# A change to a kernel

A Trainium2 kernel in raw Bass. Each change is traced through the code before it is run; then its result is given, and at the end why.

## The inputs

From the reference program:

~~~python
D_MODEL = 1024
BATCH = 1
SEQ = 1024
DEPTH = 1
DEC_BATCH = 8
DEC_SEQ = 16
PAST_LEN = 512
CHUNK = 64
RET_HEADS = 4
RET_DK = 128
RET_DV = 128
ROPE_BASE = 10000.0
ATT_HEADS = 4
ATT_HEAD_DIM = 128
IDX_HEADS = 8
IDX_DIM = 64
TOPK_MAX = 256
Q_BLOCK = 128
NUM_BUCKETS = 32
MAX_DISTANCE = 128
N_GROUPS = 4
EXPERTS_PER_GROUP = 8
N_EXPERTS = N_GROUPS * EXPERTS_PER_GROUP
TOP_E = 2
D_EXPERT = 256
ROW_BLOCK = 128
EPS = 1e-6
NEG_INF = -1e30
RET_WIDTH = RET_HEADS * RET_DV
ATT_WIDTH = ATT_HEADS * ATT_HEAD_DIM
MIX_WIDTH = RET_WIDTH + ATT_WIDTH
PROJ_SIZES = (RET_HEADS * RET_DK, RET_HEADS * RET_DK, RET_WIDTH, RET_WIDTH, ATT_WIDTH, ATT_WIDTH, ATT_WIDTH, IDX_HEADS * IDX_DIM, IDX_DIM, IDX_HEADS)
N_PROJ = 2 * RET_HEADS * RET_DK + 2 * RET_WIDTH + 3 * ATT_WIDTH + IDX_HEADS * IDX_DIM + IDX_DIM + IDX_HEADS
kernel_name = 'hybrid_retention_dsa_hmoe_stream'
_drawn_inputs = setup_inputs
def setup_inputs(seed: int = 0) -> dict:
    key = jax.random.key(seed)
    ks = jax.random.split(key, 20)
    f32 = jnp.float32
    def nrm(k, shape, scale):
        return jax.random.normal(k, shape, f32) * scale
    return {
        'x_prompt': nrm(ks[0], (BATCH, SEQ, D_MODEL), 1.0),
        'x_sample': nrm(ks[1], (DEC_BATCH, DEC_SEQ, D_MODEL), 1.0),
        'cache_attn_k': nrm(ks[2], (DEPTH, DEC_BATCH, PAST_LEN, ATT_HEADS, ATT_HEAD_DIM), 1.0),
        'cache_attn_v': nrm(ks[3], (DEPTH, DEC_BATCH, PAST_LEN, ATT_HEADS, ATT_HEAD_DIM), 1.0),
        'cache_idx_k': nrm(ks[4], (DEPTH, DEC_BATCH, PAST_LEN, IDX_DIM), 1.0),
        'state_ret': nrm(ks[5], (DEPTH, DEC_BATCH, RET_HEADS, RET_DK, RET_DV), 1.0),
        'rel_bias': nrm(ks[6], (NUM_BUCKETS, ATT_HEADS), 0.1),
        'g_mix': 1.0 + nrm(ks[7], (DEPTH, D_MODEL), 0.01),
        'w_in': nrm(ks[8], (DEPTH, D_MODEL, N_PROJ), D_MODEL ** -0.5),
        'g_ret': 1.0 + nrm(ks[9], (DEPTH, RET_WIDTH), 0.01),
        'w_out': nrm(ks[10], (DEPTH, MIX_WIDTH, D_MODEL), MIX_WIDTH ** -0.5),
        'g_ffn': 1.0 + nrm(ks[11], (DEPTH, D_MODEL), 0.01),
        'w_group': nrm(ks[12], (DEPTH, D_MODEL, N_GROUPS), D_MODEL ** -0.5),
        'b_group': nrm(ks[13], (DEPTH, N_GROUPS), 0.01),
        'w_expert_router': nrm(ks[14], (DEPTH, D_MODEL, N_GROUPS, EXPERTS_PER_GROUP), D_MODEL ** -0.5),
        'b_expert_router': nrm(ks[15], (DEPTH, N_GROUPS, EXPERTS_PER_GROUP), 0.01),
        'w_gate': nrm(ks[16], (DEPTH, N_EXPERTS, D_MODEL, D_EXPERT), D_MODEL ** -0.5),
        'w_up': nrm(ks[17], (DEPTH, N_EXPERTS, D_MODEL, D_EXPERT), D_MODEL ** -0.5),
        'w_down': nrm(ks[18], (DEPTH, N_EXPERTS, D_EXPERT, D_MODEL), D_EXPERT ** -0.5),
        'g_final': 1.0 + nrm(ks[19], (D_MODEL,), 0.01),
    }
def setup_inputs(seed=0):
    import zlib
    import numpy as np
    out = dict(_drawn_inputs(seed))
    spreads = {}
    factors = {'rel_bias': 4.443,
     'b_group': 5.485,
     'b_expert_router': 11.05,
     'g_final': 181.986,
     'g_ret': 4.652,
     'g_ffn': 2.695}
    for name, (base, spread) in spreads.items():
        noise = np.random.default_rng([zlib.crc32(name.encode()), seed]).standard_normal(out[name].shape)
        drawn = base * np.exp(spread * noise) if base else spread * noise
        out[name] = __import__('jax').numpy.asarray(drawn.astype(out[name].dtype))
    for name, factor in factors.items():
        out[name] = (out[name] * factor).astype(out[name].dtype)
    return out
~~~

## The kernel

This version passes the check below. Parts that the changes do not touch are left out, as marked.

~~~python
import math
from contextlib import ExitStack
import numpy as np
import concourse.bass as bass
from concourse import mybir
F32 = mybir.dt.float32
I32 = mybir.dt.int32
F32R = mybir.dt.float32r
ALU = mybir.AluOpType
ACT = mybir.ActivationFunctionType
AX = mybir.AxisListType.X
P = 128
D = 1024
KD = D // P
SEQ, NB, NS, PAST = 1024, 8, 16, 512
TP = SEQ // P
T = TP + 1
NTOK = T * P
RH = AH = 4
IH, ID = 8, 64
# ... lines 21 to 29 left out
BUCKETS, MAXDIST = 32, 128
COL = dict(rq=0, rk=512, rv=1024, rg=1536, aq=2048, ak=2560, av=3072, iq=3584, ik=4096, iw=4160)
# ... lines 32 to 37 left out
BY_DVE, BY_ACT = (0, 1, 2), (3, 4, 5, 6)
# ... lines 39 to 96 left out
CONST, CAT = const_table()
LATE = CAT["before"][0]
# ... lines 99 to 101 left out
def build(nc, i_, o_):
    ctx = ExitStack()
    with ctx:
# ... lines 105 to 107 left out
        def bank(n, start=0, width=512):
            return psum[:, 512 * n + start:512 * n + start + width]
# ... lines 110 to 112 left out
        def place(at, words, pattern=None, dtype=F32, **kw):
            places.append(at)
            a = nc.alloc_sbuf_tensor_at(f"place{len(places)}", [P, words], dtype, offset=arena_at + 4 * at, align_bytes=4)[:, :]
            return a.rearrange(pattern, **kw) if pattern else a
        def take(words, pattern=None, **kw):
            top[0] += words
            return place(top[0] - words, words, pattern, **kw)
        def take_rounded(words, pattern=None, **kw):
            return take(words, pattern, dtype=F32R, **kw)
        def back_to(mark):
            assert top[0] <= WORDS, top[0]
            top[0] = mark
        cst = take(LATE)
        def C(name):
            start, end = CAT[name]
            return cst[:, start:end] if start < LATE else cst_late[:, start - LATE:end - LATE]
        ident = C("ident")
# ... lines 130 to 132 left out
        iw = take(T * IH, "p (t h) -> p t h", t=T)
# ... lines 134 to 139 left out
        mark_h = top[0] = -(-top[0] // 8) * 8
        hT = take(KD * NTOK, "p (k n) -> p k n", k=KD)
# ... lines 142 to 144 left out
        hT_hi = take_rounded(KD * NTOK, "p (k n) -> p k n", k=KD)
        hT_lo = place(mark_h, KD * NTOK, "p (k n) -> p k n", F32R, k=KD)
        mark_hi = top[0]
        top[0] = mark_mix
        iq_zero = take(IH * 4 * P, "p (h b c) -> p h b c", h=IH, b=4)
# ... lines 150 to 156 stand in the diff
        w_idx = take(KD * 648, "p (k n) -> p k n", k=KD)
# ... lines 158 to 164 stand in the diff
        pair_at = top[0] - (NSC - 1) * IH * P
        ik_hi, ik_lo = (take_rounded(SEQ) for _ in range(2))
        iq_low = [take_rounded(3 * P, "p (j c) -> p j c", j=3) for _ in range(2)]
        ikT_s = take(P)
        idx_cache = take(16 * P, "p (s b c) -> p s b c", s=4, b=4)
        ik_rows = take(T * 72, "p (t c) -> p t c", t=T)
        ssq, rstd = take(T), take(T)
        onehot = take(384)
        rel_sb = take(AH)
        bias_vec = take(384)
        first_reached = [place(pair_at + j * IH * P, n // 4).bitcast(mybir.dt.uint8) for j, n in enumerate(SCORES[:-1])]
# ... lines 176 to 179 left out
        assert top[0] <= mark
# ... lines 181 to 195 left out
        w4_first = place(mark_mix + 4 * NTOK, KD * 384, "p (k n) -> p k n", k=KD)
# ... lines 197 to 286 left out
        consts_in = sem("consts_in")
        x_landed = [sem(f"x_landed{n}") for n in range(3)]
        w_idx_in, small_in = sem("w_idx_in"), sem("small_in")
        ssq_done, ms_done, rstd_done, h_done, tr_done, hT_done = (sem(n) for n in ("ssq_done", "ms_done", "rstd_done", "h_done", "tr_done", "hT_done"))
        proj1_done, proj1_read = sem("proj1_done"), sem("proj1_read")
# ... lines 292 to 294 left out
        idx_out = sem("idx_out")
        idx_done, relu_done, acc_done = sem("idx_done"), sem("relu_done"), sem("acc_done")
        dve = sem("dve")
        low_done, hi_done, lo_done = sem("low_done"), sem("hi_done"), sem("lo_done")
# ... lines 299 to 309 left out
        w_in = i_["w_in"][0].rearrange("(p k) n -> p k n", k=KD)
        x_p = i_["x_prompt"].rearrange("a s d -> (a s) d")
        x_s = i_["x_sample"].rearrange("b s d -> (b s) d")
        def x_tile(t):
            return x_p[t * P:(t + 1) * P, :] if t < TP else x_s
        bias_dram = nc.dram_tensor("bias_vectors", (AH, P, 3 * P), F32).ap()
        passes = [(j, h) for j in range(NSC - 2, -1, -1) for h in range(IH)]
        for h in range(IH):
# ... lines 318 to 320 left out
        BIG = 2.0 ** 100
        ATT = P ** -0.5
        ORDER = [0, 1, 2, 3, TP, 4, 5, 6, 7]
# ... lines 324 to 329 stand in the diff
            return b + 1 if b < TP else 5
        def groups_before(i):
            return sum(GROUPS[:i])
        def logit_banks(b, start=0, width=None):
            return bank(3 if b == TP else 2 * (b % 2), start, width or P * key_tiles(b))
# ... lines 335 to 378 left out
        h2_out = [sem(f"h2_out{n}") for n in range(2)]
        (wo_ps, x1_done, h2_done, h2tr_ps, h2T_done, rt_ps, rt_done) = (sem(n) for n in (
            "wo_ps", "x1_done", "h2_done", "h2tr_ps", "h2T_done", "rt_ps", "rt_done"))
# ... lines 382 to 406 stand in the diff
                for m, n in enumerate(("rq", "rk", "rv", "rg")):
                    c0 = COL[n] + h * P
                    sp.dma_start(w_raw[:, :, m * P:(m + 1) * P], w_in[:, :, c0:c0 + P]).then_inc(w_raw_in, 16)
            def load_attention_weights(h, to):
# ... lines 411 to 416 stand in the diff
            sp.dma_start(bias_dram, bias_vec[0:AH, :].unsqueeze(1).broadcast_to([AH, P, 3 * P])).then_inc(bias_out, 16)
            sp.wait_ge(acc_done, len(passes))
            sp.wait_ge(idx_out, 32)
            sp.wait_ge(bias_out, 16)
            def load_head_tables(h):
                sp.dma_start(head_c[h % 2], i_["head_tables"][:, h * HEAD_W:(h + 1) * HEAD_W]).then_inc(head_in[h % 2], 16)
                sp.dma_start(head_g[h % 2], i_["g_ret"][0:1, h * P:(h + 1) * P].partition_broadcast(P).rearrange("p a n -> p (a n)")).then_inc(head_in[h % 2], 16)
            sp.wait_ge(search_done, 1)
            sp.dma_start(rot_cos, i_["rot_cos"]).then_inc(rot_in, 16)
            sp.dma_start(rot_sin, i_["rot_sin"]).then_inc(rot_in, 16)
            load_head_tables(0)
            load_head_tables(1)
            sp.dma_start(s_old, i_["state_ret"][0, :, 0].rearrange("b k v -> k b v")).then_inc(s_old_in, 16)
# ... lines 430 to 432 left out
            for h in range(RH):
# ... lines 434 to 438 left out
                sp.wait_ge(state_done, TP * (h + 1))
                sp.dma_start(o_["ret_p"][0, 0, h], state[(T * (h % 2) + TP - 1) % 2]).then_inc(state_out, 16)
# ... lines 441 to 443 left out
                if h + 1 < RH:
                    sp.dma_start(s_old, i_["state_ret"][0, :, h + 1].rearrange("b k v -> k b v")).then_inc(s_old_in, 16)
# ... lines 446 to 449 left out
            def load_cached(h, i):
                name, b = ("cache_attn_k", i) if i < NB else ("cache_attn_v", i - NB)
                last = (2 * NB * h + i) - RING
                if last >= 0:
# ... lines 454 to 458 left out
                    else:
                        sp.wait_ge(ov_ps, T * used + ORDER.index(TP) + 1)
                sp.dma_start(cache_ring[i % RING], i_[name][0, b, :, h].rearrange("(s p) c -> p s c", p=P)).then_inc(cache_in[i % RING], 16)
            sp.wait_ge(ret_done, 1)
            for h in range(AH):
# ... lines 464 to 470 left out
                for kv, m in (("k", 0), ("v", 1)):
                    sp.dma_start(o_[f"new_{kv}_p"][0, 0, :, h].rearrange("(t p) c -> p t c", p=P), akv[:, 0:TP, m * P:(m + 1) * P]).then_inc(kv_out, 16)
                    sp.dma_start(o_[f"new_{kv}_s"][0, :, :, h].rearrange("b s c -> (b s) c"), akv[:, TP, m * P:(m + 1) * P]).then_inc(kv_out, 16)
# ... lines 474 to 478 left out
                if h + 1 == AH:
                    sp.wait_ge(pj_done, 12 * AH)
                    sp.dma_start(w_out, i_["w_out"][0].rearrange("(c p) n -> p c n", p=P)).then_inc(w_out_in, 16)
                    sp.dma_start(g_ffn, i_["g_ffn"][0:1, :].partition_broadcast(P).rearrange("p a n -> p (a n)")).then_inc(w_out_in, 16)
# ... lines 483 to 486 left out
            sp.dma_start(x1[:, 0:3, :], i_["x_prompt"][0, 0:3 * P, :].rearrange("(t p) d -> p t d", p=P)).then_inc(x_landed[0], 16)
            sp.dma_start(w_route[:, :, 0:NG], i_["w_group"][0].rearrange("(p k) n -> p k n", k=KD)).then_inc(route_in, 16)
            sp.dma_start(w_route[:, :, NG:], i_["w_expert_router"][0].rearrange("(p k) g e -> p k (g e)", k=KD)).then_inc(route_in, 16)
            sp.dma_start(cst_late, i_["const"][:, LATE:]).then_inc(route_in, 16)
            sp.dma_start(b_route[:, 0:NG], i_["b_group"][0:1, :].partition_broadcast(P).rearrange("p a n -> p (a n)")).then_inc(route_in, 16)
            sp.dma_start(b_route[:, NG:], i_["b_expert_router"][0:1].rearrange("a g e -> a (g e)").partition_broadcast(P).rearrange("p a n -> p (a n)")).then_inc(route_in, 16)
            sp.dma_start(x1[:, 3:6, :], i_["x_prompt"][0, 3 * P:6 * P, :].rearrange("(t p) d -> p t d", p=P)).then_inc(x_landed[1], 16)
            sp.dma_start(x1[:, 6:8, :], i_["x_prompt"][0, 6 * P:8 * P, :].rearrange("(t p) d -> p t d", p=P)).then_inc(x_landed[2], 16)
            sp.dma_start(x1[:, 8, :], i_["x_sample"].rearrange("b s d -> (b s) d")).then_inc(x_landed[2], 16)
# ... lines 496 to 498 left out
            def load_gate_up(e):
                sp.dma_start(w_gu[e % 3][:, 0], i_["w_gate"][0, e].rearrange("(p k) n -> p k n", k=KD)).then_inc(gu_in[e % 3], 16)
                sp.dma_start(w_gu[e % 3][:, 1], i_["w_up"][0, e].rearrange("(p k) n -> p k n", k=KD)).then_inc(gu_in[e % 3], 16)
            def load_down(e):
                sp.dma_start(w_dn[e % 3], i_["w_down"][0, e].rearrange("(p k) n -> p k n", k=2)).then_inc(dn_in[e % 3], 16)
# ... lines 504 to 507 left out
            sp.dma_start(h2_dram[TP * P:, :], h2[TP % 2]).then_inc(h2_out[TP % 2], 16)
# ... lines 509 to 529 left out
            with sp.Fori(0, NOVER) as i:
                with sp.If(i < n_over):
# ... lines 532 to 534 left out
                    w_g, w_u, w_d = (i_[n][0, bass.ds(e, 1)] for n in ("w_gate", "w_up", "w_down"))
# ... lines 536 to 544 left out
            sp.dma_start(g_final, i_["g_final"].rearrange("(a n) -> a n", a=1).partition_broadcast(P).rearrange("p a n -> p (a n)")).then_inc(g_final_in, 16)
            y_p, y_s = o_["y_p"].rearrange("a s d -> (a s) d"), o_["y_s"].rearrange("b s d -> (b s) d")
            for t in range(T):
                sp.wait_ge(out_done, t + 1)
                sp.dma_start(y_p[t * P:(t + 1) * P, :] if t < TP else y_s, out_rows[t % 3]).then_inc(y7_out[t % 3], 16)
# ... lines 550 to 552 left out
        def _(pool):
# ... lines 554 to 556 left out
            def move_lows(n):
                tiles = query_tiles(n)
                for c in range(4):
                    g = 5 * n + c
                    low = iq_low[(4 * n + c) % 2][:, 0:len(tiles), :]
# ... lines 562 to 576 stand in the diff
            pool.memset(q_zero, 0.0).then_inc(pool_set, 1)
            pool.memset(v_zero, 0.0).then_inc(pool_set, 1)
            pool.wait_ge(pool_set, 3)
            pool.wait_ge(consts_in, 32)
            with pool.Fori(0, RH // 2) as pair:
                for x in range(2 * T + 1):
                    n, t, m, b = 2 * T * pair + x, x % T, x // T, x % 2
                    if x < 2 * T:
# ... lines 585 to 595 left out
                        decay = kdec[m][:, int(t == TP):int(t == TP) + 1].broadcast_to([P, P])
                        pool.tensor_tensor(k_dec[b], qk_rot[b][:, P:2 * P], decay, ALU.mult).then_inc(kdec_done, 1)
                        if t == TP:
                            if m == 0:
                                pool.wait_ge(fill_out, 16)
                            else:
                                pool.wait_ge(u_ps, n - TP)
# ... lines 603 to 644 left out
                pool.wait_ge(ms_done, 2 * T + t + 1)
                pool.tensor_tensor(rstd7[:, t:t + 1], ssq7[:, t:t + 1], half, ALU.pow).then_inc(rstd_done, 1)
                if t + FETCHED < T:
                    fetch(t + FETCHED)
# ... lines 649 to 662 stand in the diff
                            nc.scalar.copy(iqT_s[:, c, :], bank(4 + g % 4, 2 * P, P))
                        got = bank(4 + g % 4, 0, P * len(tiles)).rearrange("p (j c) -> p j c", j=len(tiles))
                        nc.scalar.copy(iq_pair[0:64, tiles[0]:tiles[-1] + 1, 2 * c, :], got[0:64])
                        last = nc.scalar.copy(iq_pair[64:128, tiles[0]:tiles[-1] + 1, 2 * c + 1, :], got[64:128])
                    else:
                        w = min(SEQ - 384 * n, 384)
                        if n == 2:
# ... lines 670 to 691 stand in the diff
                nc.scalar.copy(ikT_cache[:, b, :], bank(4 + g % 4)).then_inc(proj1_read, 1)
            for u, (j, h) in enumerate(passes):
                act.wait_ge(idx_done, u + 1)
                if u >= 2:
                    act.wait_ge(acc_done, u - 1)
                nc.scalar.activation(relu[u % 2][:, 0:SCORES[j]], bank(2 * (u % 4), 0, SCORES[j]), ACT.Relu,
                                     scale=ID ** -0.5).then_inc(relu_done, 1)
# ... lines 699 to 701 left out
            act.wait_ge(consts_in, 32)
            def high_weights(h):
                act.wait_ge(w_raw_in, 64 * h + 64)
                for c in range(4):
                    nc.scalar.copy(w_hi[:, 2 * c:2 * c + 2, :], w_raw[:, 2 * c:2 * c + 2, :]).then_inc(w_hi_done, 1)
            def rows(pair, x):
# ... lines 708 to 712 left out
                nc.scalar.copy(qkv[b], bank(4 + b, 0, 3 * P)).then_inc(proj_copied, 1)
# ... lines 714 to 725 left out
            def signs(tiles):
                for j in tiles:
                    last = nc.scalar.activation(reached[j], score[j], ACT.Sign, bias=pivot.bitcast(F32)[:, j:j + 1], scale=-1.0,
                                                accum_out=minus[:, j - BY_ACT[0]:j - BY_ACT[0] + 1])
                return last
            with act.Fori(0, RH // 2) as pair:
                for step in range(2 * T + 3):
# ... lines 733 to 753 left out
                    if 1 <= step <= 2 * T:
                        act.wait_ge(qkT_ps, n)
                        nc.scalar.copy(qkT[(step - 1) % 2], bank(6, 0, 2 * P)).then_inc(qkT_done, 1)
# ... lines 757 to 759 left out
            def attention(h, w_from, last_head=False):
                act.wait_ge(w_att_in, 48 * h + 48)
                for c in range(4):
                    nc.scalar.copy(w4_hi[:, 2 * c:2 * c + 2, :], w_from[:, 2 * c:2 * c + 2, :]).then_inc(w_hi_done, 1)
                if w_from is w4_raw:
                    act.wait_ge(kv_out, 64 * h)
                for g in range(12):
                    act.wait_ge(pj_done, 12 * h + g + 1)
                    to = aqT[:, 384 * g:384 * g + 384] if g < 3 else akv[:, g - 3, :]
                    nc.scalar.copy(to, bank(g % 4, 0, 384 if g < 3 else 2 * P)).then_inc(pj_read, 1)
                for m in range(3):
                    act.wait_ge(kt_ps, 3 * h + m + 1)
                    w = min(4, T - 4 * m) * P
                    nc.scalar.copy(akT[:, 512 * m:512 * m + w], bank(4 + m % 2, 0, w)).then_inc(kt_done, 1)
                def cached_columns(c):
# ... lines 775 to 777 left out
                    nc.scalar.copy(kT_cache[c % 2], bank(6)).then_inc(kc_done, 1)
                for i in range(T + 1):
                    if i < 4:
                        cached_columns(2 * i)
                    if i < T:
                        act.wait_ge(nb_done, T * h + i + 1)
                        w = P * key_tiles(ORDER[i])
                        nc.scalar.activation(prob[i % 2][:, 0:w], prob[i % 2][:, 0:w], ACT.Exp,
                                             bias=neg_max[i % 2], scale=ATT, accum_out=row_sum[i % 2]).then_inc(ex_done, 1)
                    if i < 4:
                        cached_columns(2 * i + 1)
                    if i >= 1:
                        if i >= 3:
                            act.wait_ge(ov_ps, T * h + i - 2)
                        for m in range(GROUPS[i - 1]):
                            act.wait_ge(tp_ps, GROUPS_PER_HEAD * h + groups_before(i - 1) + m + 1)
                            w = min(4, key_tiles(ORDER[i - 1]) - 4 * m)
                            nc.scalar.copy(probT[(i - 1) % 2][:, 4 * m:4 * m + w, :], bank(TURNED[m], 0, w * P)).then_inc(tp_read, 1)
                    if last_head and i >= 6:
                        act.wait_ge(w_out_in, 32)
                        for c in (2 * i - 12, 2 * i - 11):
                            nc.scalar.copy(w_out_hi[:, c, :], w_out[:, c, :]).then_inc(w_hi_done, 1)
# ... lines 800 to 804 left out
            def high_mix(t):
                if t >= 2:
                    act.wait_ge(wo_ps, t - 1)
                nc.scalar.copy(mix_hi[t % 2], mixT[:, :, t * P:(t + 1) * P]).then_inc(mix_hi_done, 1)
            high_mix(0)
            high_mix(1)
            for t in range(T + 1):
                if t < T:
# ... lines 813 to 816 left out
                    nc.scalar.activation(h2[t % 2], x1[:, t, :], ACT.Square, accum_out=ssq5[:, t:t + 1]).then_inc(ssq_done, 1)
                if t + 2 < T:
                    high_mix(t + 2)
                if t >= 1:
# ... lines 821 to 823 left out
                    nc.scalar.copy(h2T[(t - 1) % 2], bank(4, 0, D).rearrange("p (k n) -> p k n", k=KD)).then_inc(h2T_done, 1)
# ... lines 825 to 830 left out
            def rows_hi(e):
# ... lines 832 to 834 left out
                nc.scalar.copy(xT_hi[e % 2], bank(2, 0, D).rearrange("p (k n) -> p k n", k=KD)).then_inc(xT_hi_done, 1)
            def gate_up_hi(e, part):
# ... lines 837 to 841 left out
                nc.scalar.copy(w_gu_hi[e % 2][:, :, ks, :], w_gu[e % 3][:, :, ks, :]).then_inc(w_hi_done, 1)
            def down_hi(e):
# ... lines 844 to 846 left out
                nc.scalar.copy(w_dn_hi[e % 2], w_dn[e % 3]).then_inc(w_hi_done, 1)
            def hidden_hi(e):
# ... lines 849 to 851 left out
                nc.scalar.copy(hidT_hi[e % 2], bank(4, 0, DE).rearrange("p (k n) -> p k n", k=2)).then_inc(hidT_hi_done, 1)
# ... lines 853 to 857 left out
            def rows_out(e):
# ... lines 859 to 861 left out
                nc.scalar.copy(y_rows[e % 2][:, 0:512], bank(6)).then_inc(y_act, 1)
# ... lines 863 to 883 left out
            with act.Fori(0, NOVER) as i:
                with act.If(i < n_over):
                    act.wait_ge(h2tr_ps, i + T + NE + 1)
                    nc.scalar.copy(xT_over, bank(2, 0, D).rearrange("p (k n) -> p k n", k=KD)).then_inc(h2T_done, 1)
# ... lines 888 to 891 left out
                    nc.scalar.copy(y_rows[0][:, 0:512], bank(6)).then_inc(y_act, 1)
            for t in range(T):
# ... lines 894 to 896 left out
                nc.scalar.activation(out_rows[t % 3], x1[:, t, :], ACT.Square, accum_out=ssq7[:, t:t + 1]).then_inc(ssq_done, 1)
        @block.vector
        def _(v):
            order = Order()
            v.wait_ge(consts_in, 32)
            def norm(t):
                v.wait_ge(ssq_done, t + 1)
                nc.vector.tensor_scalar(ssq[:, t:t + 1], ssq[:, t:t + 1], 1.0 / D, EPS, ALU.mult, ALU.add).then_inc(ms_done, 1)
# ... lines 905 to 911 stand in the diff
                    nc.vector.tensor_tensor(hT[:, 4 * m:4 * m + 4, t * P:(t + 1) * P],
                                            bank(2 * (t % 2) + m).rearrange("p (k n) -> p k n", k=4),
                                            g_mix[:, 4 * m:4 * m + 4].unsqueeze(2).broadcast_to([P, 4, P]), ALU.mult).then_inc(hT_done, 1)
# ... lines 915 to 921 stand in the diff
                        if u >= 2:
                            v.wait_ge(pair_in[u % 2], 32 * (u // 2))
                        got = bank(4 + g % 4, 0, P * len(tiles)).rearrange("p (j c) -> p j c", j=len(tiles))
                        for m in range(2):
                            rows = slice(64 * m, 64 * m + 64)
                            last = nc.vector.tensor_tensor(iq_low[u % 2][rows, 0:len(tiles), :], got[rows],
                                                           iq_pair[rows, tiles[0]:tiles[-1] + 1, 2 * c + m, :].bitcast(F32), ALU.subtract)
                    else:
                        w = min(SEQ - 384 * n, 384)
# ... lines 931 to 955 stand in the diff
            v.wait_ge(both_cross, 32)
            v.wait_ge(zeroed, 1)
            for b in range(4):
                for m in range(2):
                    cols = slice(32 * b + 16 * m, 32 * b + 16 * m + 16)
                    nc.vector.tensor_copy(iq_zero[64 * m:64 * m + 64, :, b, cols], iq_both[64 * m:64 * m + 64, :, cols]).then_inc(iq_zero_done, 1)
            v.wait_ge(bias_ps, 1)
            nc.vector.tensor_scalar(bias_vec[0:AH, :], bank(4, 0, 384)[0:AH, :], bank(4, 0, 1)[0:AH, :], P ** 0.5,
                                    ALU.subtract, ALU.mult).then_inc(bias_vec_done, 1)
            v.wait_ge(proj1_read, 15 + T)
            order.link(v, nc.vector.tensor_scalar(iw, ik_rows[:, :, ID:ID + IH], IH ** -0.5, None, ALU.mult))
            for u, (j, h) in enumerate(passes):
# ... lines 968 to 976 left out
                if h < IH - 1:
# ... lines 978 to 984 left out
                order.link(v, nc.vector.tensor_scalar(first_reached[j], sc, 0.0, 0.5 - topk(j), ALU.is_ge, ALU.add, accum_out=count[:, j:j + 1]))
# ... lines 986 to 1011 left out
            v.wait_ge(consts_in, 32)
            before, order.n = order.n, 0
            search_first(0)
            with v.Fori(0, RH // 2) as pair:
                order.base = before + LINKS_PER_PAIR * pair
                for step in range(2 * T + 2):
# ... lines 1018 to 1046 left out
                    if step in (0, T):
                        for c in range(4):
                            v.wait_ge(w_hi_done, 8 * pair + 4 * (step // T) + c + 1)
                            nc.vector.tensor_tensor(w_lo[:, 2 * c:2 * c + 2, :], w_raw[:, 2 * c:2 * c + 2, :],
                                                    w_hi[:, 2 * c:2 * c + 2, :].bitcast(F32), ALU.subtract).then_inc(w_lo_done, 1)
                    if searches:
                        count_above(BY_DVE[:2])
                    if step >= 2:
# ... lines 1055 to 1061 left out
                        elif t < TP:
                            v.wait_ge(state_done, 2 * TP * pair + TP * m + t)
# ... lines 1064 to 1096 left out
            def low_weights(h, w_from):
                for c in range(4):
                    v.wait_ge(w_hi_done, 4 * RH + 4 * h + c + 1)
                    nc.vector.tensor_tensor(w4_lo[:, 2 * c:2 * c + 2, :], w_from[:, 2 * c:2 * c + 2, :],
                                            w4_hi[:, 2 * c:2 * c + 2, :].bitcast(F32), ALU.subtract).then_inc(w_lo_done, 1)
# ... lines 1102 to 1124 left out
            def attention(h, first=False, last_head=False):
# ... lines 1126 to 1130 left out
                for i in range(T + 2):
                    if i < T:
# ... lines 1133 to 1138 left out
                        nc.vector.tensor_tensor_reduce(prob[i % 2][:, 0:w], logit_banks(b), mask(b), 1.0, -3e38, ALU.add, ALU.max,
                                                       accum_out=row_max[i % 2]).then_inc(lm_done, 1)
# ... lines 1141 to 1154 left out
                    if last_head and i >= 7:
                        for c in (2 * i - 14, 2 * i - 13):
                            v.wait_ge(w_hi_done, 4 * RH + 4 * AH + c + 1)
                            nc.vector.tensor_tensor(w_out_lo[:, c, :], w_out[:, c, :], w_out_hi[:, c, :].bitcast(F32), ALU.subtract).then_inc(w_lo_done, 1)
# ... lines 1159 to 1165 left out
            def low_mix(t):
                v.wait_ge(mix_hi_done, t + 1)
                nc.vector.tensor_tensor(mixT_lo[:, :, t * P:(t + 1) * P], mixT[:, :, t * P:(t + 1) * P], mix_hi[t % 2].bitcast(F32),
                                        ALU.subtract).then_inc(mix_lo_done, 1)
# ... lines 1170 to 1174 left out
            def choose(x, start, end):
# ... lines 1176 to 1185 left out
                tt(t_g[0][:, tiles], g_log, wide(g_max[:, tiles], NG), ALU.subtract).then_inc(exp_ready, 1)
# ... lines 1187 to 1206 left out
                tt(gap[:, tiles], top_logit[:, 1, tiles], top_logit[:, 0, tiles], ALU.subtract).then_inc(exp_ready, 1)
# ... lines 1208 to 1217 left out
            def ranks(x, start, end):
                n, tiles = end - start, slice(start, end)
# ... lines 1220 to 1228 left out
                        last = ts(at_row(j, t), C("column"), slot_row[:, j, t:t + 1], C("frame")[:, t:t + 1], ALU.is_equal, ALU.mult)
                last.then_inc(rows_done, 1)
            for t in range(T + 2):
# ... lines 1232 to 1238 stand in the diff
                    v.wait_ge(ssq_done, T + t + 1)
                    nc.vector.tensor_scalar(ssq5[:, t:t + 1], ssq5[:, t:t + 1], 1.0 / D, EPS, ALU.mult, ALU.add).then_inc(ms_done, 1)
                    v.wait_ge(rstd_done, T + t + 1)
# ... lines 1242 to 1263 left out
            L(v, tt(e_base, e_incl, e_blk, ALU.subtract))
# ... lines 1265 to 1267 left out
            L(v, tt(beyond, beyond, main, ALU.subtract))
# ... lines 1269 to 1282 left out
            def rows_lo(e):
                v.wait_ge(xT_hi_done, e + 1)
                nc.vector.tensor_tensor(xT_lo[e % 2], bank(2, 0, D).rearrange("p (k n) -> p k n", k=KD), xT_hi[e % 2].bitcast(F32),
                                        ALU.subtract).then_inc(h2T_done, 1)
            def gate_up_lo(e, part):
                v.wait_ge(w_hi_done, gate_up_split(e, part))
                ks = slice(4 * part, 4 * part + 4)
                nc.vector.tensor_tensor(w_gu_lo[e % 3][:, :, ks, :], w_gu[e % 3][:, :, ks, :], w_gu_hi[e % 2][:, :, ks, :].bitcast(F32),
                                        ALU.subtract).then_inc(w_lo_done, 1)
            def down_lo(e):
                v.wait_ge(w_hi_done, down_split(e))
                nc.vector.tensor_tensor(w_dn_lo[e % 3], w_dn[e % 3], w_dn_hi[e % 2].bitcast(F32), ALU.subtract).then_inc(w_lo_done, 1)
            def hidden_lo(e):
                v.wait_ge(hidT_hi_done, e + 1)
                nc.vector.tensor_tensor(hidT_lo[e % 2], bank(4, 0, DE).rearrange("p (k n) -> p k n", k=2), hidT_hi[e % 2].bitcast(F32),
                                        ALU.subtract).then_inc(hidT_done, 1)
# ... lines 1299 to 1338 left out
            for t in range(T + 1):
# ... lines 1340 to 1350 left out
                if t < T:
                    v.wait_ge(ssq_done, 2 * T + t + 1)
                    nc.vector.tensor_scalar(ssq7[:, t:t + 1], ssq7[:, t:t + 1], 1.0 / D, EPS, ALU.mult, ALU.add).then_inc(ms_done, 1)
# ... lines 1354 to 1391 stand in the diff
                g += 1
            pe.wait_ge(proj1_read, g - 3)
            assert g % 4 == 0
            nc.tensor.matmul(bank(4, 0, 384)[0:AH, :], rel_sb[0:BUCKETS, :], onehot[0:BUCKETS, :], start=True, stop=True).then_inc(bias_ps, 1)
            pe.wait_ge(low_done, 15)
            pe.wait_ge(pair_in[0], 32 * 6)
            pe.wait_ge(pair_in[1], 32 * 6)
            for u, (j, h) in enumerate(passes):
                if u == 2:
                    pe.wait_ge(proj1_read, g)
# ... lines 1402 to 1404 left out
                half_rows = slice(64 * (h % 2), 64 * (h % 2) + 64)
                to = 2 * (u % 4)
                if j < NSC - 1:
                    for c in range(0, SCORES[j], 512):
                        w = min(512, SCORES[j] - c)
                        nc.tensor.matmul(bank(to, c, w), iq_pair[:, j, h, :], ik_hi[:, c:c + w], start=True, stop=False)
                        last = nc.tensor.matmul(bank(to, c, w), iq_pair[:, j, h, :], ik_lo[:, c:c + w], start=False, stop=True)
                else:
                    pe.wait_ge(iq_zero_done, 8)
                    pe.wait_ge(proj1_read, g)
                    for b in range(4):
                        nc.tensor.matmul(bank(to, 0, PAST), iq_zero[:, h, b, :], ikT_cache[:, b, :], start=b == 0, stop=b == 3)
                    last = nc.tensor.matmul(bank(to + 1, 0, P), iqT_s[half_rows, h // 2, :], ikT_s[half_rows, :], start=True, stop=True)
                last.then_inc(idx_done, 1)
            def turn_qk(n, b):
                pe.wait_ge(rot_done, n + 1)
                nc.tensor.transpose(bank(6, 0, P), qk_rot[b][:, 0:P], ident)
                nc.tensor.transpose(bank(6, P, P), qk_rot[b][:, P:2 * P], ident).then_inc(qkT_ps, 1)
# ... lines 1423 to 1425 left out
            def outputs(pair, step):
# ... lines 1427 to 1433 left out
                if 1 <= t < TP:
                    pe.wait_ge(state_done, TP * h + t)
                    last = nc.tensor.matmul(bank(1, 0, P), qkT[b][:, 0:P], state[1 - b], start=False, stop=True)
                if t == TP:
                    pe.wait_ge(state_done, TP * h + TP)
# ... lines 1439 to 1446 left out
                if t < TP:
# ... lines 1448 to 1451 left out
                    nc.tensor.matmul(bank(3), k_dec[b], v_zero[:, 4:8, :], start=True, stop=True).then_inc(u_ps, 1)
            def turn_out(n, step):
                pe.wait_ge(on_done, n + 1)
# ... lines 1455 to 1461 stand in the diff
                    rows = slice(t * P, (t + 1) * P)
                    def earlier():
                        if step >= 3:
# ... lines 1465 to 1471 left out
                    for k in range(KD if step < 2 * T else 0):
# ... lines 1473 to 1475 left out
                        nc.tensor.matmul(bank(4 + b), hT_hi[:, k, rows], w_hi[:, k, :], start=k == 0, stop=False)
                        nc.tensor.matmul(bank(4 + b), hT_hi[:, k, rows], w_lo[:, k, :], start=False, stop=False)
                        last = nc.tensor.matmul(bank(4 + b), hT_lo[:, k, rows], w_hi[:, k, :], start=False, stop=k == KD - 1)
# ... lines 1479 to 1489 left out
            with pe.Fori(0, AH) as h:
# ... lines 1491 to 1524 left out
                def logits(b):
                    q = aqT[:, b * P:(b + 1) * P]
                    near = max(0, (b - 1) * P)
                    if b >= 2:
                        pe.wait_ge(lm_done, T * h + ORDER.index(b - 2) + 1)
                    if b == 5:
                        pe.wait_ge(lm_done, T * h + ORDER.index(TP) + 1)
# ... lines 1532 to 1594 left out
            def expert_ranks(x, start, end):
                pe.wait_ge(picks_done, x + 1)
                to = bank(7, start * NE, (end - start) * NE)
                nc.tensor.matmul(to, C("before"), picked_pe[:, start:end, :], start=True, stop=False)
# ... lines 1599 to 1603 left out
            for t in range(T + 2):
                if t < T:
# ... lines 1606 to 1608 left out
                    for m in range(2):
                        for c in range(8):
                            if t == m == 0:
                                pe.wait_ge(w_lo_done, 4 * RH + 4 * AH + c + 1)
                            cols, to = slice(512 * m, 512 * m + 512), bank(2 * (t % 2) + m)
# ... lines 1614 to 1677 left out
            def down(e):
# ... lines 1679 to 1683 left out
                for half_n in range(2):
                    cols = slice(512 * half_n, 512 * half_n + 512)
# ... lines 1686 to 1723 left out
def program(nc, arrays):
    i_ = {n: nc.dram_tensor(f"in_{n}", a.shape, F32, kind="ExternalInput").ap() for n, a in arrays.items()}
# ... lines 1726 to 1736 left out
~~~

## The check

Each version is built for the chip and then run in the instruction-level simulator with its race detector on. The run must end, and the outputs must be finite and agree with the reference within bounds. A version can fail by a data race, a semaphore race, a deadlock, NaN or inf, wrong values, a read of memory that it has not written, or a refusal by the build. The simulator fills memory that was never written with NaN and refuses most reads of bytes that still belong to an earlier tile.

## Change 1, to the kernel above

~~~diff
--- before.py
+++ after.py
@@ -150,7 +150,10 @@
         iqT_s = take(4 * P, "p (c n) -> p c n", c=4)
         w_raw = take(KD * 512, "p (k n) -> p k n", k=KD)
         top[0] -= KD * 512
-        x_in = [take(D) for _ in range(3)]
+        x_three = [place(LATE, 3 * D, "p (t d) -> p t d", t=3), take(3 * D, "p (t d) -> p t d", t=3)]
+        x_in = [x_three[0 if 3 <= t < 6 else 1][:, t % 3] for t in range(T)]
+        squared0 = [place(LATE + 3 * D + D * n, D) for n in range(2)]
+        assert LATE + 5 * D <= mark_h
         h_norm = [take(D)]
         assert top[0] <= mark
         top[0] = mark_hi
@@ -158,7 +161,7 @@
         top[0] -= KD * 648
         relu = [take(D) for _ in range(2)]
         ikT_cache = take(4 * PAST, "p (b s) -> p b s", b=4)
-        iq_both = take(IH * P, "p (h c) -> p h c", h=IH)
+        iq_both = place(LATE, IH * P, "p (h c) -> p h c", h=IH)
         top[0] = mark_hi + KD * 648
         h_norm.append(take(D))
         iq_pair = take_rounded((NSC - 1) * IH * P, "p (j h c) -> p j h c", j=NSC - 1, h=IH)
@@ -324,6 +327,12 @@
         GROUPS = [2 if b == TP else (b + 4) // 4 for b in ORDER]
         def rounds_before(step):
             return step - 1 - step // T
+        def projected_group(n, c):
+            return 8 * n + c
+        def rows_group(t):
+            return 8 * (t // 3) + 5 + t % 3
+        def x_in_landed(t):
+            return (x_landed[t], 16) if t < 3 else (x_landed[0 if t < 6 else 1 if t < TP else 2], 32)
         def query_tiles(n):
             return [b - FIRST_B for b in range(max(3 * n, FIRST_B), min(3 * n + 3, TP))]
         def key_tiles(b):
@@ -382,25 +391,24 @@
         block = ctx.enter_context(nc.Block())
         @block.sync
         def _(sp):
-            sp.dma_start(cst, i_["const"][:, 0:LATE]).then_inc(consts_in, 16)
-            def load_frames(t):
-                if t >= 3:
-                    sp.wait_ge(h_done, t - 2)
-                sp.dma_start(x_in[t % 3], x_tile(t)).then_inc(x_landed[t % 3], 16)
-            for t in range(8):
-                load_frames(t)
+            for t in range(3):
+                sp.dma_start(x_in[t], x_tile(t)).then_inc(x_landed[t], 16)
                 if t == 0:
+                    sp.dma_start(cst, i_["const"][:, 0:LATE]).then_inc(consts_in, 16)
                     sp.dma_start(g_mix, i_["g_mix"][0].rearrange("(p k) -> p k", k=KD)).then_inc(consts_in, 16)
-                if t == 2:
-                    for to, c0, n in ((0, COL["iq"], 512), (512, COL["ik"], ID), (576, COL["ik"], ID + IH)):
-                        sp.dma_start(w_idx[:, :, to:to + n], w_in[:, :, c0:c0 + n]).then_inc(w_idx_in, 16)
-                    for s in range(4):
-                        src = i_["cache_idx_k"][0, :, s * P:(s + 1) * P, :].rearrange("b p c -> p b c")
-                        sp.dma_start(idx_cache[:, s].rearrange("p b (m c) -> p (b m) c", m=2), src).then_inc(small_in, 16)
-                    sp.dma_start(onehot[0:BUCKETS, :], i_["onehot"]).then_inc(small_in, 16)
-                    sp.dma_start(rel_sb[0:BUCKETS, :], i_["rel_bias"]).then_inc(small_in, 16)
-            load_frames(8)
-            sp.wait_ge(proj1_read, 24)
+            for to, c0, n in ((0, COL["iq"], 512), (512, COL["ik"], ID), (576, COL["ik"], ID + IH)):
+                sp.dma_start(w_idx[:, :, to:to + n], w_in[:, :, c0:c0 + n]).then_inc(w_idx_in, 16)
+            sp.wait_ge(h_done, 1)
+            sp.dma_start(x_three[0], x_p[3 * P:6 * P, :].rearrange("(t p) d -> p t d", p=P)).then_inc(x_landed[0], 16)
+            sp.wait_ge(h_done, 3)
+            sp.dma_start(x_three[1][:, 0:2], x_p[6 * P:8 * P, :].rearrange("(t p) d -> p t d", p=P)).then_inc(x_landed[1], 16)
+            sp.dma_start(x_three[1][:, 2], x_s).then_inc(x_landed[2], 16)
+            for s in range(4):
+                src = i_["cache_idx_k"][0, :, s * P:(s + 1) * P, :].rearrange("b p c -> p b c")
+                sp.dma_start(idx_cache[:, s].rearrange("p b (m c) -> p (b m) c", m=2), src).then_inc(small_in, 16)
+            sp.dma_start(onehot[0:BUCKETS, :], i_["onehot"]).then_inc(small_in, 16)
+            sp.dma_start(rel_sb[0:BUCKETS, :], i_["rel_bias"]).then_inc(small_in, 16)
+            sp.wait_ge(proj1_read, projected_group(2, 3) + 1)
             sp.dma_start(iq_both[64:128, 0::2, :], iqT_s[0:64]).then_inc(both_cross, 16)
             sp.dma_start(iq_both[0:64, 1::2, :], iqT_s[64:128]).then_inc(both_cross, 16)
             def load_head_weights(h):
@@ -411,6 +419,7 @@
                 for m, n in enumerate(("aq", "ak", "av")):
                     sp.dma_start(to[:, :, m * P:(m + 1) * P], w_in[:, :, COL[n] + h * P:COL[n] + (h + 1) * P]).then_inc(w_att_in, 16)
             load_head_weights(0)
+            sp.wait_ge(proj1_read, rows_group(TP) + 1)
             sp.dma_start(o_["new_ki_p"][0, 0].rearrange("(t p) c -> p t c", p=P), ik_rows[:, 0:TP, 0:ID]).then_inc(idx_out, 16)
             sp.dma_start(o_["new_ki_s"][0].rearrange("b s c -> (b s) c"), ik_rows[:, TP, 0:ID]).then_inc(idx_out, 16)
             sp.wait_ge(bias_vec_done, 1)
@@ -562,15 +571,26 @@
                     pool.wait_ge(low_done, g + 1)
                     pool.dma_start(iq_pair[64:128, tiles[0]:tiles[-1] + 1, 2 * c, :], low[0:64]).then_inc(pair_in[c % 2], 16)
                     pool.dma_start(iq_pair[0:64, tiles[0]:tiles[-1] + 1, 2 * c + 1, :], low[64:128]).then_inc(pair_in[c % 2], 16)
-            for t in range(T):
+            def inverse_root(t):
                 pool.wait_ge(ms_done, t + 1)
                 pool.tensor_tensor(rstd[:, t:t + 1], ssq[:, t:t + 1], half, ALU.pow).then_inc(rstd_done, 1)
-                if t in (4, 7, 8):
-                    move_lows((4, 7, 8).index(t))
-            pool.wait_ge(hi_done, 3)
-            pool.wait_ge(proj1_done, 24)
-            for k in range(KD):
-                pool.tensor_tensor(hT_lo[:, k, :], hT[:, k, :], hT_hi[:, k, :], ALU.subtract).then_inc(lo_done, 1)
+            def low_frames(n):
+                pool.wait_ge(hi_done, n + 1)
+                pool.wait_ge(proj1_done, 8 * n + 8)
+                cols = slice(384 * n, 384 * n + 384)
+                for k in range(KD):
+                    pool.tensor_tensor(hT_lo[:, k, cols], hT[:, k, cols], hT_hi[:, k, cols], ALU.subtract).then_inc(lo_done, 1)
+            for t in range(5):
+                inverse_root(t)
+            move_lows(0)
+            for t in range(5, 8):
+                inverse_root(t)
+            low_frames(0)
+            move_lows(1)
+            inverse_root(8)
+            low_frames(1)
+            move_lows(2)
+            low_frames(2)
             pool.wait_ge(search_done, 1)
             pool.wait_ge(idx_out, 32)
             pool.wait_ge(bias_out, 16)
@@ -649,14 +669,14 @@
         @block.scalar
         def _(act):
             def squares(t):
-                act.wait_ge(x_landed[t % 3], 16 * (t // 3 + 1))
+                act.wait_ge(*x_in_landed(t))
                 if t >= 2:
-                    act.wait_ge(tr_done, t - 1)
-                nc.scalar.activation(h_norm[t % 2], x_in[t % 3], ACT.Square, accum_out=ssq[:, t:t + 1]).then_inc(ssq_done, 1)
+                    act.wait_ge(ssq_done, t - 1)
+                nc.scalar.activation(squared0[t % 2], x_in[t], ACT.Square, accum_out=ssq[:, t:t + 1]).then_inc(ssq_done, 1)
             def projected(n):
                 tiles = query_tiles(n)
                 for c in range(5):
-                    g = 5 * n + c
+                    g = projected_group(n, c)
                     act.wait_ge(proj1_done, g + 1)
                     if c < 4:
                         if n == 2:
@@ -670,22 +690,29 @@
                             nc.scalar.copy(ikT_s, bank(4 + g % 4, w, P))
                         last = nc.scalar.copy(ik_hi[:, 384 * n:384 * n + w], bank(4 + g % 4, 0, w))
                     last.then_inc(proj1_read, 1)
+            def high_frames(n):
                 act.wait_ge(hT_done, 2 * (3 * n + 3))
                 for m in range(2):
                     last = nc.scalar.copy(hT_hi[:, 4 * m:4 * m + 4, 384 * n:384 * n + 384], hT[:, 4 * m:4 * m + 4, 384 * n:384 * n + 384])
                 last.then_inc(hi_done, 1)
-            for t in range(5):
+            def key_rows(n):
+                for t in range(3 * n, 3 * n + 3):
+                    g = rows_group(t)
+                    act.wait_ge(proj1_done, g + 1)
+                    nc.scalar.copy(ik_rows[:, t, :], bank(4 + g % 4, 0, ID + IH)).then_inc(proj1_read, 1)
+            for t in range(6):
                 squares(t)
             projected(0)
-            for t in range(5, 8):
+            for t in range(6, T):
                 squares(t)
+            high_frames(0)
+            key_rows(0)
+            high_frames(1)
             projected(1)
-            squares(8)
+            key_rows(1)
+            high_frames(2)
             projected(2)
-            for t in range(T):
-                g = 15 + t
-                act.wait_ge(proj1_done, g + 1)
-                nc.scalar.copy(ik_rows[:, t, :], bank(4 + g % 4, 0, ID + IH)).then_inc(proj1_read, 1)
+            key_rows(2)
             for b in range(4):
                 g = 15 + T + b
                 act.wait_ge(proj1_done, g + 1)
@@ -905,7 +932,7 @@
                 if t >= 2:
                     v.wait_ge(tr_done, t - 1)
                 v.wait_ge(rstd_done, t + 1)
-                nc.vector.tensor_scalar(h_norm[t % 2], x_in[t % 3], rstd[:, t:t + 1], None, ALU.mult).then_inc(h_done, 1)
+                nc.vector.tensor_scalar(h_norm[t % 2], x_in[t], rstd[:, t:t + 1], None, ALU.mult).then_inc(h_done, 1)
             def columns(t):
                 v.wait_ge(tr_done, t + 1)
                 for m in range(2):
@@ -915,7 +942,7 @@
             def lows(n):
                 tiles = query_tiles(n)
                 for c in range(5):
-                    g = 5 * n + c
+                    g = projected_group(n, c)
                     v.wait_ge(proj1_read, g + 1)
                     if c < 4:
                         u = 4 * n + c
@@ -931,25 +958,22 @@
                         last = nc.vector.tensor_tensor(ik_lo[:, 384 * n:384 * n + w], bank(4 + g % 4, 0, w),
                                                        ik_hi[:, 384 * n:384 * n + w].bitcast(F32), ALU.subtract)
                     last.then_inc(low_done, 1)
+            norm(0)
+            norm(1)
             for t in range(3):
-                norm(t)
                 columns(t)
-            norm(3)
-            norm(4)
+                norm(t + 2)
             lows(0)
-            columns(3)
-            norm(5)
-            columns(4)
-            columns(5)
-            norm(6)
-            norm(7)
+            for t in range(3, 6):
+                columns(t)
+                norm(t + 2)
             lows(1)
             columns(6)
             norm(8)
             columns(7)
             columns(8)
             lows(2)
-            v.wait_ge(proj1_read, 24)
+            v.wait_ge(proj1_read, projected_group(2, 3) + 1)
             nc.vector.tensor_copy(iq_both[0:64, 0::2, :], iqT_s[0:64]).then_inc(both_same, 1)
             nc.vector.tensor_copy(iq_both[64:128, 1::2, :], iqT_s[64:128]).then_inc(both_same, 1)
             v.wait_ge(both_same, 2)
@@ -1232,7 +1256,7 @@
                 if t < T:
                     v.wait_ge(wo_ps, t + 1)
                     n = t // 3
-                    v.wait_ge(x_landed[n], 48 + (32 if n == 2 else 16))
+                    v.wait_ge(x_landed[n], 32 + (32 if n == 2 else 16))
                     nc.vector.tensor_tensor(x1[:, t, :], bank(2 * (t % 2), 0, D), x1[:, t, :], ALU.add).then_inc(x1_done, 1)
                     if t + 2 < T:
                         low_mix(t + 2)
@@ -1354,38 +1378,51 @@
         @block.tensor
         def _(pe):
             pe.wait_ge(consts_in, 32)
-            g = 0
-            for n in range(3):
-                for t in range(3 * n, 3 * n + 3):
-                    pe.wait_ge(h_done, t + 1)
-                    if t >= 2:
-                        pe.wait_ge(hT_done, 2 * (t - 1))
-                    for k in range(KD):
-                        last = nc.tensor.transpose(bank(2 * (t % 2) + k // 4, (k % 4) * P, P),
-                                                   h_norm[t % 2].rearrange("p (d k) -> p k d", k=KD)[:, k, :], ident)
-                    last.then_inc(tr_done, 1)
+            def turn_frames(t):
+                pe.wait_ge(h_done, t + 1)
+                if t >= 2:
+                    pe.wait_ge(hT_done, 2 * (t - 1))
+                for k in range(KD):
+                    last = nc.tensor.transpose(bank(2 * (t % 2) + k // 4, (k % 4) * P, P),
+                                               h_norm[t % 2].rearrange("p (d k) -> p k d", k=KD)[:, k, :], ident)
+                last.then_inc(tr_done, 1)
+            def bank_drained(g):
+                if g >= 4:
+                    n, c = divmod(g - 4, 8)
+                    if n < 3 and c < 5:
+                        pe.wait_ge(low_done, 5 * n + c + 1)
+                    else:
+                        pe.wait_ge(proj1_read, g - 3)
+            def project(n):
                 pe.wait_ge(hT_done, 2 * (3 * n + 3))
                 pe.wait_ge(w_idx_in, 48)
                 for c in range(5):
+                    g = projected_group(n, c)
                     start, w = (384 * n, 384) if c == 4 or n else (FIRST_B * P, P)
-                    if g >= 4:
-                        pe.wait_ge(low_done, g - 3)
+                    bank_drained(g)
                     for k in range(KD):
                         last = nc.tensor.matmul(bank(4 + g % 4, 0, w), w_idx[:, k, c * P:(c + 1) * P], hT[:, k, start:start + w],
                                                 start=k == 0, stop=k == KD - 1)
                     last.then_inc(proj1_done, 1)
-                    g += 1
-            for t in range(T):
-                pe.wait_ge(low_done, min(g - 3, 15))
-                pe.wait_ge(proj1_read, g - 3)
-                for k in range(KD):
-                    last = nc.tensor.matmul(bank(4 + g % 4, 0, ID + IH), hT[:, k, t * P:(t + 1) * P], w_idx[:, k, 576:648],
-                                            start=k == 0, stop=k == KD - 1)
-                last.then_inc(proj1_done, 1)
-                g += 1
+            def project_rows(n):
+                for t in range(3 * n, 3 * n + 3):
+                    g = rows_group(t)
+                    bank_drained(g)
+                    for k in range(KD):
+                        last = nc.tensor.matmul(bank(4 + g % 4, 0, ID + IH), hT[:, k, t * P:(t + 1) * P], w_idx[:, k, 576:648],
+                                                start=k == 0, stop=k == KD - 1)
+                    last.then_inc(proj1_done, 1)
+            for n in range(3):
+                for t in range(3 * n, 3 * n + 3):
+                    turn_frames(t)
+                if n:
+                    project_rows(n - 1)
+                project(n)
+            project_rows(2)
+            g = 15 + T
             pe.wait_ge(small_in, 96)
             for b in range(4):
-                pe.wait_ge(proj1_read, g - 3)
+                bank_drained(g)
                 for s in range(4):
                     last = nc.tensor.transpose(bank(4 + g % 4, s * P, P), idx_cache[:, s, b, :], ident)
                 last.then_inc(proj1_done, 1)
@@ -1455,7 +1492,7 @@
                 if step >= 1:
                     pe.wait_ge(mix_done, n)
                 nc.tensor.transpose(bank(7, 0, P), o_norm[step % 2], ident).then_inc(mix_ps, 1)
-            pe.wait_ge(lo_done, KD)
+            pe.wait_ge(lo_done, 3 * KD)
             with pe.Fori(0, RH // 2) as pair:
                 for step in range(2 * T + 3):
                     n, t, m, b = 2 * T * pair + step, step % T, step // T, step % 2
~~~

### Trace

1. Hunks in order.
- Allocation: `x_in` becomes nine views over two 3*D-word buffers, one at `LATE` and one at the start of `w_raw`; `squared0` takes LATE+3D..LATE+5D.
- `iq_both` moves from the `w_idx` area to `LATE`.
- Helpers `projected_group`, `rows_group`, `x_in_landed`.
- SP: new loads on `x_landed`, `consts_in`, `small_in`; waits on `h_done` and `proj1_read`.
- Pool: `low_frames(n)` splits the `hT_lo` work; `lo_done` rises to 24.
- ACT: `squares` writes `squared0`; `high_frames` and `key_rows` interleave.
- DVE: new order; `x_in[t]`; `iq_both` copies wait for 20; the later `x_landed` base is 32.
- PE: group order over banks 4-7, `bank_drained`, `lo_done` wait 3*KD.

2. Group numbers. PE issues project(0) g=0..4, project_rows(0) 5..7, project(1) 8..12, rows(1) 13..15, project(2) 16..20, rows(2) 21..23, then `g = 15 + T` = 24..27. `rows_group(3)`=8+5+0=13 and `rows_group(8)`=16+5+2=23. ACT reads in the order projected(0), key_rows(0), projected(1), key_rows(1), projected(2), key_rows(2), cache: the same sequence. So `proj1_done >= g+1` and `proj1_read >= g+1` each name the right group.

3. Does any bank get overwritten early? g=5,6,7 wait `low_done` 2,3,4 (readers of g=1,2,3). g=8 waits `low_done` 5. g=9 has g-4=5, so it waits `proj1_read` 6, the ACT read of g=5. g=12 waits `low_done` 6, g=16 waits 10, g=17 waits `proj1_read` 14. g=24 has divmod(20,8)=(2,4), `low_done` 15; g=25 waits `proj1_read` 22. DVE increments `low_done` five times per n, so 5n+c+1 is right, and each low follows `v.wait_ge(proj1_read, g + 1)`, which keeps ACT and DVE apart in the bank. The bias matmul into bank 4 follows `proj1_read` 25. The PSUM bank rule holds.

4. Input landing. x_landed[0] gets 16 (tile 0), then 16 (tiles 3-5); [1] gets tile 1, then 6-7; [2] gets tile 2, then 8. `x_in_landed` gives 16 for t<3, then 32 on indices 0,0,0,1,1,2. Can the second increment meet the first wait? Tiles 3-5 are issued after `h_done` 1, which needs `ssq_done` 1, so ACT has passed the wait for tile 0; tiles 6-8 are issued after `h_done` 3. The Trainium skill's DMA page warns about two DMAs in flight on one semaphore; here the first is complete before the second is issued. Later totals are 48, 48 and 64, matching `32 + (32 if n == 2 else 16)`.

5. Overwriting x_three[1]. Tiles 6,7,8 replace 0,1,2. `sp.wait_ge(h_done, 3)` proves norm(0..2) complete, and their squares were complete before them. x_three[0] is written once by tiles 3-5. Shapes: [P,3,D], [P,2,D] and [P,D] against matching rearranged sources.

6. `squared0`. squares(t) writes slot t%2 after `ssq_done` t-1, the completion of squares(t-2). Nobody reads it. `h_norm` loses its ACT writer; DVE writes it only after `tr_done` t-1, the transposes of t-2. Closed.

7. What else owns LATE..LATE+5D? Of the takes between `cst` and `mark_h`, only `iw` is printed, and it is written after `proj1_read` 24, past all squares. The other takes (130-132, 134-139) are left out, and whether `g_mix` or `half` falls there cannot be read. The assert bounds the region by `mark_h`, so it misses `hT`, and `cst` ends at `LATE`.

8. `iq_both` at LATE..LATE+D. DVE and SP write it after `proj1_read` 20. Group 19 follows all turns on PE, hence norm(3..5) has read x_three[0]. `squared0` begins at LATE+3D and is not touched. Its source `iqT_s` is filled at g=16..19, so 20 is exactly enough. The old place shared `w_idx`, still read by g=20..23; the move avoids that. DVE waits for `both_cross` 32 before reading it. If accumulated scores reuse this space, DVE writes them after its own `iq_both` reads, which raise the `iq_zero_done` that PE waits for in the sample pass. Relu and `ikT_cache` still overlay `w_idx`; the first `ikT_cache` write follows `proj1_done` 25, after PE's last `w_idx` use at g=23.

9. `w_raw` is loaded after the same wait for 20. It covers 4096 words: 3D of x plus D of `h_norm[0]`. Tile 8's square and norm precede `h_done` 9, and its transposes precede g=16 on PE, which completes matmuls in order. Ordered. The `ik_rows` output has its own wait for 24, after the last row copy.

10. `hT_lo` lies at `mark_h`, over `hT`. Pool low_frames(n) rewrites columns 384n..384n+383. Readers of those columns: project(n) and rows(n), groups 8n..8n+7, closed by `proj1_done` 8n+8; ACT's split, closed by `hi_done` n+1. project(0)'s query start is FIRST_B*P with width P, inside frame 0 as `query_tiles(0)` uses it. DVE columns(6..8) write 768 and up, disjoint from frames 0 and 1. Three times eight increments give 24 = `3 * KD`.

11. Is there a cycle at the start? DVE: norm 0,1; columns 0, norm 2; columns 1, norm 3; columns 2, norm 4. norm(4) needs `tr_done` 3 and `rstd_done` 5; PE has turned 2 on `h_done` 3, and Pool does 0..4 first. ACT squares 0..5 need tiles up to 5, available after `h_done` 1. Then projected(0) needs project(0), which needs only `hT_done` 6 and the weights; lows(0) follows. u=2,3 wait `pair_in` 32 from Pool's move_lows(0), which runs before inverse_root(5).

12. Middle. norm(5) needs `rstd_done` 6, after move_lows(0), which needs `low_done` 4: done. norm(6), norm(7) need `ssq_done` 7,8: ACT's squares follow projected(0), and tiles 6-8 need only `h_done` 3. PE turns 3,4,5, rows(0), then project(1). g=9 needs ACT key_rows(0), which needs high_frames(0), already satisfied. ACT high_frames(1) needs `hT_done` 12, from columns(5), before lows(1). Pool low_frames(0) needs `hi_done` 1 and `proj1_done` 8, neither depending on Pool's later work. lows(1) u=4,5 need `pair_in` 64, complete; u=6 needs 96, from move_lows(1) c=0, which needs only `low_done` 6.

13. Last trips. norm(8) needs `rstd_done` 9, after low_frames(0) and move_lows(1) (`low_done` 9): available since lows(1) precedes it. PE turn 8 follows, then rows(1), project(2). Pool low_frames(1) needs `hi_done` 2 and `proj1_done` 16; g=15 waits `low_done` 9 only. Then move_lows(2) serves u=10,11, which need 160 on their semaphore: five moves each. Final `pair_in` is 192 = 32*6. PE g=21..23 need `low_done` 12..14, and low_frames(2) waits for 24 last. No cycle.

14. `consts_in` still totals 32 and `small_in` 96. `g % 4` is 0 at 28. The unchanged `move_lows` uses 5n+c with `low_done`, which still counts by five. Landings of `proj1_read` beyond 20 do not upset the relaxed waits already checked.

15. No fault is found. The riskiest new access is the early in-place `hT_lo` write, closed by `pool.wait_ge(proj1_done, 8 * n + 8)` with `hi_done`; the residual risk is the unprinted owners of the area after `LATE`. The forecast is a pass.

Verdict before the run: it passes the check (chance of passing: 84 in 100).

### Result

The version passed the check. It also gave the right result on a Trainium2 chip.

## Why change 1 passed

A near version failed with a data race:

~~~text
RaceCondition: Single-core race (core 0)
WRITE(place51_99) without proper synchronization with prior op READ(place51_99) that updates idx_out to 16, but this WRITE only waited on idx_out >= 0. The prior op is SDMA packets on HWDGE queue of SP (qSPDynamicHW) engines 0,1,2,3,4,5,6,7,8,9,10,11,12,13,14,15 (#23 on engine 0).
Prior Instruction I-333 :  SP DMACopy out=[dt.float32@out_new_ki_p_set:[[64, 128], [8192, 8], [1, 64]]] in=[dt.float32@place51_99_set:[[648, 128], [72, 8], [1, 64]]] queue=qSPDynamicHW mode=Copy oob_is_err=True cce_op=AluOpType.bypass single_packet=False ant_dge_precooked=True  update:S[idx_out]+=16
[cut]
~~~

From that version to this one:

~~~diff
--- before.py
+++ after.py
@@ -420,4 +420,5 @@
                     sp.dma_start(to[:, :, m * P:(m + 1) * P], w_in[:, :, COL[n] + h * P:COL[n] + (h + 1) * P]).then_inc(w_att_in, 16)
             load_head_weights(0)
+            sp.wait_ge(proj1_read, rows_group(TP) + 1)
             sp.dma_start(o_["new_ki_p"][0, 0].rearrange("(t p) c -> p t c", p=P), ik_rows[:, 0:TP, 0:ID]).then_inc(idx_out, 16)
             sp.dma_start(o_["new_ki_s"][0].rearrange("b s c -> (b s) c"), ik_rows[:, TP, 0:ID]).then_inc(idx_out, 16)
~~~

It holds because each reordered reader has its own count. The early shared SP wait is now `projected_group(2, 3) + 1` = 20. At 20 the groups 0 to 19 are read, and these include rows of tiles 0 to 5 only (groups 5 to 7 and 13 to 15). Tiles 6, 7 and 8 are groups 21 to 23, copied later by ACT's `key_rows(2)`. The old single wait for 24 covered `iqT_s` and all nine row copies; the new one covers `iqT_s` but only the first six row copies.

The line that keeps the output right is `sp.wait_ge(proj1_read, rows_group(TP) + 1)`, that is 8*2+5+2+1 = 24.

Without it the near version raced. The message names a DMA into `out_new_ki_p` that reads `place51_99` with 8 steps of 72 in a 648-word row. That is `ik_rows[:, 0:TP, 0:ID]`, since 9*72 = 648. The writer is not named; likely it is a `key_rows(2)` copy into tile 6 or 7, which waits for no `idx_out`. The `new_ki_s` DMA had the same exposure on tile 8, not reported in the printed part.

The deciding rule, a read ordered by a semaphore after the write it needs, comes from the code and the message. The passing version also ran correctly on the chip.

The trace in hindsight. The forecast was right. Step 9 decided it for the proven risk: "its own wait for 24, after the last row copy", recounted as `rows_group(8) + 1` = 24. It gave one clause to this and the last step ranked `hT_lo` as riskier.

Step 11 is false in "which needs only `hT_done` 6 and the weights": group 4 of project(0) also waits for `low_done` 1 in `bank_drained`. That count comes from the first low of lows(0), which waits for `proj1_read` 1 and follows norm(4) on DVE; neither needs group 4, so no cycle follows.

Step 12 is false in "which needs only `low_done` 6": Pool reaches `move_lows(1)` after `inverse_root(5)` to `inverse_root(7)` and `low_frames(0)`, so `hi_done` 1 and `proj1_done` 8 are needed too. Both come before `low_done` 6, so no cycle follows.

Step 7 rested on left-out allocations and step 8 on a guess about reuse by the scores. The pass settles the doubt about other owners of the area after `LATE` as far as the check and the chip run show.

To carry over. When producer groups are renumbered or interleaved and a shared wait is lowered, list every DMA issued after that wait and recount, for each, the group that writes its last source bytes. Here `ik_rows` needed 24 while `iqT_s` needed only 20.
